# A change to a kernel

A Trainium2 kernel in Tile. Each change is traced through the code before it is run; then its result is given, and at the end why.

## The inputs

From the reference program:

~~~python
D_MODEL = 1024
BATCH = 1
SEQ = 2048
DEPTH = 2
N_EVEN = (DEPTH + 1) // 2
N_ODD = DEPTH // 2
NSA_HEADS = 8
NSA_KV_HEADS = 2
NSA_GROUP = NSA_HEADS // NSA_KV_HEADS
NSA_HEAD_DIM = 64
NSA_WIDTH = NSA_HEADS * NSA_HEAD_DIM
NSA_KV_WIDTH = NSA_KV_HEADS * NSA_HEAD_DIM
CMP_BLOCK = 32
CMP_STRIDE = 16
SLC_BLOCK = 64
SLC_TOPK = 8
WINDOW = 512
Q_BLOCK = 128
FORCE_BONUS = 1e4
NEG_INF = -1e30
SGU_GROUPS = 8
SGU_GROUP_DIM = 64
SGU_WIDTH = SGU_GROUPS * SGU_GROUP_DIM
SGU_CHUNK = 128
CONV_WIDTH = D_MODEL
CONV_KERNEL = 31
RMS_EPS = 1e-6
LN_EPS = 1e-5
EVEN_SPLIT_SIZES = (NSA_WIDTH, NSA_KV_WIDTH, NSA_KV_WIDTH, NSA_KV_WIDTH, NSA_KV_WIDTH,
                    NSA_KV_WIDTH, NSA_KV_WIDTH, 3 * NSA_HEADS, NSA_WIDTH,
                    SGU_WIDTH, SGU_WIDTH, SGU_WIDTH)
EVEN_IN_WIDTH = sum(EVEN_SPLIT_SIZES)
EVEN_MIX_WIDTH = NSA_WIDTH + SGU_WIDTH
kernel_name = "nsa_sgu_conformer_hybrid"
_first_inputs = setup_inputs
_narrow_inputs = setup_inputs
~~~

The reference program's inputs, by name, type and shape:

~~~text
x: float32 [1, 2048, 1024]
norm_pre: float32 [2, 1024]
norm_post: float32 [2, 1024]
even_w_in: float32 [1, 1024, 3352]
even_cmp_k_pe: float32 [1, 32, 64]
even_cmp_k_w1: float32 [1, 2048, 64]
even_cmp_k_w2: float32 [1, 64, 64]
even_cmp_v_pe: float32 [1, 32, 64]
even_cmp_v_w1: float32 [1, 2048, 64]
even_cmp_v_w2: float32 [1, 64, 64]
even_sgu_ln_g: float32 [1, 512]
even_sgu_ln_b: float32 [1, 512]
even_sgu_w: float32 [1, 8, 128, 128]
even_sgu_b: float32 [1, 8, 128]
even_w_out: float32 [1, 1024, 1024]
odd_w_in: float32 [1, 1024, 3072]
odd_dw_w: float32 [1, 31, 1024]
odd_dw_b: float32 [1, 1024]
odd_ln_g: float32 [1, 1024]
odd_ln_b: float32 [1, 1024]
odd_w_out: float32 [1, 1024, 1024]
~~~

## The kernel

This version passes the check below. Parts that the changes do not touch are left out, as marked.

~~~python
from contextlib import ExitStack
import concourse.bass as bass
import concourse.tile as tile
from concourse import mybir
from concourse.masks import make_identity
from concourse._compat import with_exitstack
F32 = mybir.dt.float32
F32R = mybir.dt.float32r
I32 = mybir.dt.int32
BF16 = mybir.dt.bfloat16
AF = mybir.ActivationFunctionType
ALU = mybir.AluOpType
AX = mybir.AxisListType
PSUM = bass.MemoryType.PSUM
DRAM = bass.MemoryType.DRAM
P = 128
S = 2048
D = 1024
KT = D // P
NT = S // P
HALF = 1024
NEG = -1e30
LOWEST = -3e38
PICKED = 1e30
TAPS = 31
RMS_EPS = 1e-6
LN_EPS = 1e-5
# ... lines 28 to 33 stand in the diff
        cuts[-2] = cuts[-1] - (cuts[-1] - cuts[-3]) // 2
    return list(zip(cuts, cuts[1:]))
class Halves:
    def __init__(self, parts):
        self.parts = parts
    def __getitem__(self, i):
        p, k, *rest = i
        return self.parts[k // 4][(p, k % 4, *rest)]
def merge(a, na, b, nb):
    ia = ib = 0
    while a is not None or b is not None:
        if b is None or (a is not None and ia * nb <= ib * na):
            if next(a, merge) is merge:
                a = None
            ia += 1
        else:
            if next(b, merge) is merge:
                b = None
            ib += 1
class Trunk:
    def __init__(self, ctx, tc, args):
        self.tc, self.nc, self.a, self.ctx = tc, tc.nc, args, ctx
        self.n = 0
        self.turns = 0
    def name(self, s):
        self.n += 1
        return f"{s}_{self.n}"
    def pool(self, ctx, name, bufs=1, space=None, side=None):
        kw = {} if space is None else {"space": space}
        if space is not DRAM:
            kw["reuse_waits"] = "tile"
        if side:
            kw["side"] = side
        return ctx.enter_context(self.tc.tile_pool(name=name, bufs=bufs, **kw))
    def tile(self, pool, shape, dt, tag, bufs=None):
        kw = {} if bufs is None else {"bufs": bufs}
        return pool.tile(shape, dt, name=self.name(tag), tag=tag, **kw)
    def split(self, hi, lo, src, hi_eng, lo_eng):
        if hi_eng is self.nc.scalar:
            self.nc.scalar.copy(hi, src)
        else:
            hi_eng.tensor_copy(hi, src)
        lo_eng.tensor_tensor(lo, src, hi.bitcast(F32), ALU.subtract)
    def rstd(self, pool, out, mean_sq, eps):
        v = self.nc.vector
        shape = list(out.shape)
        x = self.tile(pool, shape, F32, "rs_x", 2)
        i = self.tile(pool, shape, I32, "rs_i", 2)
        t = self.tile(pool, shape, F32, "rs_t", 2)
        v.tensor_scalar(x, mean_sq, eps, None, ALU.add)
        v.tensor_scalar(i, x.bitcast(I32), 1, None, ALU.logical_shift_right)
        v.tensor_scalar(out.bitcast(I32), i, -1, 0x5F3759DF, ALU.mult, ALU.add)
        v.tensor_scalar(x, x, -0.5, None, ALU.mult)
        for _ in range(3):
            v.tensor_tensor(t, out, out, ALU.mult)
            v.tensor_tensor(t, t, x, ALU.mult)
            v.scalar_tensor_tensor(out, t, 1.5, out, ALU.add, ALU.mult)
    def load_w(self, pool, pieces):
        nc = self.nc
        n = sum(p.shape[1] for p in pieces)
        raw = self.tile(pool, [P, KT, n], F32, "wraw", 1)
        o = 0
        for p in pieces:
            w = p.shape[1]
            nc.sync.dma_start(raw[:, :, o:o + w], p.rearrange("(k p) n -> p k n", p=P))
            o += w
        hi = self.tile(pool, [P, KT, n], F32R, "whi")
        lo = self.tile(pool, [P, KT, n], F32R, "wlo")
        self.split(hi, lo, raw, nc.scalar, nc.gpsimd)
        return hi, lo
    def dense_T(self, w, c0, hs):
        nc = self.nc
        whi, wlo = w
        outs = []
        for hhi, hlo in hs:
            o = self.tile(self.ps, [P, 512], F32, "A")
            for k in range(KT):
                wk = slice(c0, c0 + P)
                nc.tensor.matmul(o, whi[:, k, wk], hhi[:, k], start=(k == 0), stop=False)
                nc.tensor.matmul(o, whi[:, k, wk], hlo[:, k], start=False, stop=False)
                nc.tensor.matmul(o, wlo[:, k, wk], hhi[:, k], start=False, stop=(k == KT - 1))
            outs.append(o)
        return outs
    def dense_N(self, out, h, t0, w, c0, n):
        nc = self.nc
        whi, wlo = w
        hhi, hlo = h
        for k in range(KT):
            nc.tensor.matmul(out, hhi[:, k, t0:t0 + P], whi[:, k, c0:c0 + n],
                             start=(k == 0), stop=False)
            nc.tensor.matmul(out, hhi[:, k, t0:t0 + P], wlo[:, k, c0:c0 + n],
                             start=False, stop=False)
            nc.tensor.matmul(out, hlo[:, k, t0:t0 + P], whi[:, k, c0:c0 + n],
                             start=False, stop=(k == KT - 1))
    def load_rows(self, pool, rows, tags=None, tag="xin", bufs=4, pair_bufs=1):
# ... lines 129 to 135 stand in the diff
                x = pair[:, j % 2]
            self.nc.sync.dma_start(x, r)
            xs.append(x)
        return xs
    def normed_T(self, pool, xs, g, bufs, tags=("hhi", "hlo")):
        nc = self.nc
        n = 2 * KT // len(tags)
        parts = [self.tile(pool, [P, n, 512], F32R, t, bufs) for t in tags]
        hhi, hlo = parts if len(tags) == 2 else (Halves(parts[0:2]), Halves(parts[2:4]))
        ss = self.tile(pool, [P, 4], F32, "nss", 2)
        rs = self.tile(pool, [P, 4], F32, "nrs", 2)
        for j, x in enumerate(xs):
            junk = self.tile(pool, [P, D], BF16, "junk")
            nc.scalar.activation(junk, x, AF.Square, scale=1.0 / 32, accum_out=ss[:, j:j + 1])
        self.rstd(pool, rs, ss, RMS_EPS)
        for j, x in enumerate(xs):
            nc.vector.tensor_scalar(x, x, rs[:, j:j + 1], None, ALU.mult)
        for k in range(KT):
            pt = self.tile(self.ps, [P, 512], F32, "T", 2)
            for j in range(4):
                nc.tensor.transpose(pt[:, P * j:P * j + P], xs[j][:, P * k:P * k + P], self.ident)
            nc.scalar.activation(hhi[:, k], pt, AF.Copy, scale=g[:, k:k + 1])
            nc.vector.scalar_tensor_tensor(hlo[:, k], pt, g[:, k:k + 1], hhi[:, k].bitcast(F32),
                                           ALU.mult, ALU.subtract)
        return hhi, hlo
    def setup(self):
        nc, a = self.nc, self.a
        c = self.c = self.pool(self.ctx, "const")
        dr = self.dr = self.pool(self.ctx, "spill", 1, DRAM)
        self.q_d = dr.tile([2, 512, S], F32, name="q_d", tag="q_d")
        self.ksw_d = dr.tile([2, 256, S], F32, name="ksw_d", tag="ksw_d")
        self.vsw_d = dr.tile([S, 4, P], F32, name="vsw_d", tag="vsw_d")
        self.kvc_d = dr.tile([256, S], F32, name="kvc_d", tag="kvc_d")
# ... lines 169 to 182 stand in the diff
            self.nc.sync.dma_start(self.gpre[:, l], self.a["norm_pre"][l].rearrange("(k p) -> p k", p=P))
    def setup_sgu(self, pool):
        nc, a = self.nc, self.a
        wn = self.tile(pool, [P, D], F32, "xin", 4).rearrange("p (g j) -> p g j", g=8)
        nc.sync.dma_start(wn, a["even_sgu_w"][0].rearrange("g i j -> i g j"))
        nc.gpsimd.affine_select(out=wn, in_=wn, pattern=[[0, 8], [-1, P]], compare_op=ALU.is_ge,
                                fill=0.0, base=0, channel_multiplier=1)
        self.sw_hi = pool.tile([P, 8, P], F32R, name="sw_hi", tag="sw_hi")
        self.sw_lo = pool.tile([P, 8, P], F32R, name="sw_lo", tag="sw_lo")
        for q in range(2):
            pt = self.tile(self.ps, [P, 512], F32, "T", 2)
            for g in range(4):
                nc.tensor.transpose(pt[:, P * g:P * g + P], wn[:, 4 * q + g], self.ident)
            v = lambda t: t[:, 4 * q:4 * q + 4].rearrange("p g i -> p (g i)")
            self.split(v(self.sw_hi), v(self.sw_lo), pt, nc.scalar, nc.vector)
        self.sb = pool.tile([P, 8], F32, name="sb", tag="sb")
        nc.sync.dma_start(self.sb, a["even_sgu_b"][0].rearrange("g i -> i g"))
        self.sg = pool.tile([P, 2, 512], F32, name="sg", tag="sg")
        nc.sync.dma_start(self.sg[:, 0], a["even_sgu_ln_g"][0:1].partition_broadcast(P) if False
                          else a["even_sgu_ln_g"][0:1, :].to_broadcast([P, 512]))
        nc.sync.dma_start(self.sg[:, 1], a["even_sgu_ln_b"][0:1, :].to_broadcast([P, 512]))
    def project(self, half):
        nc, a = self.nc, self.a
        W = a["even_w_in"][0]
        t0 = half * HALF
        hp = self.hp
        col = lambda c0, n: W[:, c0:c0 + n]
        rows = lambda s: [a["x"][0, r:r + P, :] for r in range(s, s + 512, P)]
        x0 = self.load_rows(hp, rows(t0))
        wv = [self.load_w(self.wp, [col(C_V, 256)])]
        x1 = self.load_rows(hp, rows(t0 + 512), ("vhi", "vlo"))
        if half == 0:
            self.load_gpre()
        hs = [self.normed_T(hp, x, self.gpre[:, 0], 2) for x in (x0, x1)]
        if half == 0:
            self.setup_sgu(hp)
        def plain_T(w, c0, dst):
            for c, o in enumerate(self.dense_T(w, c0, hs)):
                st = self.tile(hp, [P, 512], F32, "stage", 4)
                nc.scalar.copy(st, o)
                nc.sync.dma_start(dst[:, t0 + 512 * c:t0 + 512 * c + 512], st)
        def split_T(w, c0, dst, f, scale):
            for c, o in enumerate(self.dense_T(w, c0, hs)):
                hi = self.tile(hp, [P, 512], F32R, "sthi", 2)
                lo = self.tile(hp, [P, 512], F32R, "stlo", 2)
                s = slice(t0 + 512 * c, t0 + 512 * c + 512)
                nc.scalar.mul(hi, o, scale)
                nc.vector.scalar_tensor_tensor(lo, o, scale, hi.bitcast(F32), ALU.mult, ALU.subtract)
                nc.sync.dma_start(dst[0, f:f + P, s], hi.bitcast(F32))
                nc.sync.dma_start(dst[1, f:f + P, s], lo.bitcast(F32))
        gvs = [self.tile(hp, [P, 4, 512], F32, "gv", 2) for _ in range(2)]
        wv.append(self.load_w(self.wp, [col(C_V + 256, 256)]))
        for i, w in enumerate(wv):
            for t in range(8):
                o = self.tile(self.ps, [P, 512], F32, "A")
                self.dense_N(o[:, :256], hs[t // 4], P * (t % 4), w, 0, 256)
                nc.scalar.activation(gvs[t // 4][:, t % 4, 256 * i:256 * i + 256], o[:, :256],
                                     AF.Gelu_apprx_tanh)
        w = self.load_w(self.wp, [col(C_KC, 256)])
# ... lines 242 to 244 left out
        for c in range(2):
# ... lines 246 to 248 left out
            rs = self.tile(hp, [P, 4], F32, "brs", 2)
            for t in range(4):
                st = self.tile(hp, [P, 6], F32, "bst", 2)
                nc.vector.bn_stats(st, gvs[c][:, t])
                nc.vector.bn_aggr(mv[:, t], st)
            self.rstd(hp, rs, mv[:, :, 1], LN_EPS)
            for t in range(4):
                v = gvs[c][:, t]
                nc.vector.tensor_scalar(v, v, mv[:, t, 0:1], rs[:, t:t + 1], ALU.subtract, ALU.mult)
                nc.vector.tensor_tensor(v, v, self.sg[:, 0], ALU.mult)
                nc.vector.tensor_tensor(v, v, self.sg[:, 1], ALU.add)
                self.split(vhi[:, t], vlo[:, t], v, nc.scalar, nc.vector)
            halves.append((vhi, vlo))
            if c == 0:
                w = self.load_w(self.wp, [col(C_KS, P), col(C_KW, P)])
                for ty in range(2):
                    split_T(w, P * ty, self.ksw_d, P * ty, 1.0)
            for g in range(8):
                o = self.tile(self.ps, [P, 512], F32, "A")
                for n, (wt, vt) in enumerate(((self.sw_hi, vhi), (self.sw_hi, vlo), (self.sw_lo, vhi))):
                    nc.tensor.matmul(o[:, :256], wt[:, g], vt[:, :, 64 * g:64 * g + 64],
                                     start=(n == 0), stop=(n == 2))
                nc.vector.tensor_scalar(gvs[c][:, :, 64 * g:64 * g + 64],
                                        o[:, :256].rearrange("p (n d) -> p n d", d=64),
                                        self.sb[:, g:g + 1], 0.5, ALU.add, ALU.mult)
        w = self.load_w(self.wp, [col(C_VS, P), col(C_VW, P + 24)])
        for t in range(8):
            o = self.tile(self.ps, [P, 512], F32, "A")
            self.dense_N(o[:, :280], hs[t // 4], P * (t % 4), w, 0, 280)
            kt = half * 8 + t
            st = self.tile(hp, [P, 4, P], F32R, "vstage", 2)
            self.split(st[:, :, 0:64], st[:, :, 64:128], o[:, :256].rearrange("p (y d) -> p y d", d=64),
                       nc.scalar, nc.vector)
            nc.sync.dma_start(self.vsw_d[P * kt:P * kt + P], st.bitcast(F32))
            nc.scalar.activation(self.gates[:, kt], o[:, 256:280], AF.Tanh, scale=0.5)
            nc.vector.tensor_scalar(self.gates[:, kt], self.gates[:, kt], 1.0, 0.25, ALU.add, ALU.mult)
        comp = self.compress(hp) if half == 1 else iter(())
        next(comp, None)
        for i in range(2):
            w = self.load_w(self.wp, [col(C_Q + 256 * i, 256)])
            for j in range(2):
                f = 256 * i + P * j
                split_T(w, P * j, self.q_d, f, 0.125)
                next(comp, None)
        for i in range(4):
            if i % 2 == 0:
                wu = self.load_w(self.wp, [col(C_U + P * i, 256)])
                wz = self.load_w(self.wp, [col(C_ZB + P * i, 256)])
            gu = []
            for c, o in enumerate(self.dense_T(wu, P * (i % 2), hs)):
                st = self.tile(hp, [P, 512], F32, "stage", 4)
                nc.scalar.activation(st, o, AF.Gelu_apprx_tanh)
                gu.append(st)
            for c, o in enumerate(self.dense_T(wz, P * (i % 2), hs)):
                st = gu[c]
                th = self.tile(hp, [P, 512], F32, "th", 2)
                nc.scalar.activation(th, o, AF.Tanh, scale=0.5)
                nc.vector.scalar_tensor_tensor(th, th, 1.0, o, ALU.add, ALU.mult)
                nc.vector.tensor_tensor(st, st, th, ALU.mult)
                pt = self.tile(self.ps, [P, 512], F32, "T", 2)
# ... lines 309 to 317 left out
        for i in range(2):
            w = self.load_w(self.wp, [col(C_ZA + 256 * i, 256)])
            for j in range(2):
                f = 256 * i + P * j
                for c, o in enumerate(self.dense_T(w, P * j, hs)):
                    st = self.tile(hp, [P, 512], F32, "stage", 4)
                    th = self.tile(hp, [P, 512], F32, "th", 2)
# ... lines 325 to 328 left out
    def compress(self, pool):
# ... lines 330 to 334 left out
        for ty, nm in enumerate(("k", "v")):
            w2 = self.tile(pool, [P, P], F32, "w2")
# ... lines 337 to 343 left out
            src = self.tile(pool, [P, S], F32, "vhi")
            nc.sync.dma_start(src, self.kvc_d[P * ty:P * ty + P, :])
            w1d = a[f"even_cmp_{nm}_w1"][0].rearrange("(l d) e -> d l e", d=64)
            for l in range(0, 32, 8):
                raw, bhi, blo = part(F32), part(F32R), part(F32R)
# ... lines 349 to 371 left out
            h = self.tile(pool, [P, P], F32, "hs")
            th = self.tile(pool, [P, P], F32, "cth")
# ... lines 374 to 378 left out
            o1 = self.tile(self.ps, [P, 512], F32, "A")
            nc.tensor.transpose(o1[:, :P], h, self.ident)
            hs = self.tile(pool, [P, P], F32, "cth")
            nc.scalar.copy(hs, o1[:, :P])
            o2 = self.tile(self.ps, [P, 512], F32, "A")
# ... lines 384 to 396 left out
    def attention_consts(self, c):
# ... lines 398 to 400 left out
        nc.gpsimd.affine_select(out=self.winm[:, :P], in_=self.winm[:, :P], pattern=[[1, P]],
                                compare_op=ALU.is_gt, fill=NEG, base=0, channel_multiplier=-1)
        nc.gpsimd.affine_select(out=self.winm[:, 512:], in_=self.winm[:, 512:], pattern=[[-1, P]],
                                compare_op=ALU.is_ge, fill=NEG, base=0, channel_multiplier=1)
        self.cmpm = c.tile([P, 248], F32, name="cmpm", tag="cmpm")
        nc.gpsimd.memset(self.cmpm, 0.0)
        nc.gpsimd.affine_select(out=self.cmpm, in_=self.cmpm, pattern=[[-16, 248]],
                                compare_op=ALU.is_ge, fill=NEG, base=16 * 120 - 31,
                                channel_multiplier=1)
        self.rowok = c.tile([P, 1], F32, name="rowok", tag="rowok")
        nc.gpsimd.memset(self.rowok, 1.0)
        nc.gpsimd.affine_select(out=self.rowok, in_=self.rowok, pattern=[[0, 1]],
                                compare_op=ALU.is_ge, fill=0.0, base=-31, channel_multiplier=1)
        self.bonus = c.tile([P, NT, 32], F32, name="bonus", tag="bonus")
        nc.gpsimd.memset(self.bonus, 0.0)
        for u in range(2):
            r = slice(64 * u, 64 * u + 64)
            nc.gpsimd.affine_select(out=self.bonus[r], in_=self.bonus[r], pattern=[[2, NT], [-1, 32]],
                                    compare_op=ALU.is_ge, fill=NEG, base=u, channel_multiplier=0)
            flat = self.bonus[r].rearrange("p t j -> p (t j)")
# ... lines 421 to 423 left out
    def load_q(self, qt):
        nc, ap = self.nc, self.ap_
        hi = self.tile(ap, [P, 8, P], F32R, "qhi", 3)
        lo = self.tile(ap, [P, 4, P], F32R, "qlo", 3)
        src = self.q_d[:, :, P * qt:P * qt + P].rearrange("y (h d) t -> y d h t", d=64)
# ... lines 429 to 433 left out
    def load_kv(self, c):
        nc = self.nc
        s = slice(512 * c, 512 * c + 512)
        src = self.ksw_d[:, :, s].rearrange("x (y g d) t -> x g d y t", g=2, d=64)
# ... lines 438 to 443 left out
    def scores(self, out, q, g, r, K, ks):
        nc = self.nc
        hi, lo = q
        rows = slice(64 * g, 64 * g + 64)
# ... lines 448 to 452 left out
    def stage_c(self, qt, g, q):
# ... lines 454 to 457 left out
        o = self.tile(self.ps, [P, 4, P], F32, "A", 3)
# ... lines 459 to 471 left out
        if qt >= 4:
            pad = self.tile(ap, [P, 132], F32, "pad", 2)
            tmp = self.tile(ap, [P, P], F32, "ctmp", 2)
            imp = self.tile(ap, [P, 32], F32, "imp", 2)
            half = self.tile(ap, [P, 33], F32, "half", 2)
# ... lines 477 to 479 left out
            acc = pad[:, 1:129]
# ... lines 481 to 498 left out
    def stage_s(self, qt, g, pair, q, bm, out):
# ... lines 500 to 510 left out
        for r in range(2):
            h = 2 * pair + r
            n = end - w0
            for i, (s, e) in enumerate(pieces(w0, end)):
                o = self.tile(self.ps, [P, 512], F32, "A", 3)
                self.scores(o[:, :e - s], q, g, h, self.K[:, 1], slice(s, e))
                m0 = 640 - n + s - w0
# ... lines 518 to 522 left out
                o = self.tile(self.ps, [P, 512], F32, "A", 3)
# ... lines 524 to 550 left out
    def stage_v(self, qt, g, pair, Pc, Ps, Pw):
# ... lines 552 to 559 left out
        def turn(i):
# ... lines 561 to 567 left out
            hi = self.tile(ap, [P, 512], F32R, "pth", 5)
            lo = self.tile(ap, [P, 512], F32R, "ptl", 5)
# ... lines 570 to 572 left out
            else:
                raw = self.tile(ap, [P, 512], F32, "ptr", 2)
# ... lines 575 to 580 left out
        for i in range(0, len(items) + LAG, 2):
# ... lines 582 to 584 left out
            if i >= 0:
                hi, lo = ready.pop(i)
# ... lines 587 to 593 left out
        late = (qt, g, pair) in self.units[-3:]
# ... lines 595 to 604 left out
    def attention(self):
# ... lines 606 to 609 left out
        def front(i):
# ... lines 611 to 613 left out
            if p == 0:
                if g == 0:
                    while loaded[0] <= qt // 4:
# ... lines 617 to 623 left out
        for i, (qt, g, p) in enumerate(units):
            if p == 0:
                front(i + 4)
            if i == len(units) - EARLY:
                early = self.wout_early()
            if i >= len(units) - EARLY:
                next(early, None)
# ... lines 631 to 633 left out
            if prev is None:
                for _ in s:
                    pass
# ... lines 637 to 641 left out
        for _ in self.stage_v(*prev):
            pass
    def wout_pieces(self, W, raws, places, which, w, lo):
        nc = self.nc
        w = w if w else {}
        for i in which:
            n, h = divmod(i, 2)
            w[n, h] = [self.tile(pool, [P, 4, 512], F32R, tag) for pool, tag in places[i]]
            pool, tag, *bufs = raws[i]
            raw = self.tile(pool, [P, 4, 512], F32, tag, *bufs)
            nc.sync.dma_start(raw, W[512 * h:512 * h + 512, 512 * n:512 * n + 512]
                              .rearrange("(k p) n -> p k n", p=P))
            self.split(*w[n, h], raw, nc.scalar, lo)
        return w
    def wout_early(self):
        nc = self.nc
        self.w1 = {(0, h): [self.tile(self.w1p, [P, 4, 512], F32R, f"w{h}{p}") for p in "hl"] for h in range(2)}
        for k in range(KT):
            hi, lo = (t[:, k % 4] for t in self.w1[0, k // 4])
            raw = self.tile(self.ap_, [P, 512], F32, "ptr", 2)
            nc.sync.dma_start(raw, self.a["even_w_out"][0][P * k:P * k + P, 0:512])
            self.split(hi, lo, raw, nc.scalar, nc.gpsimd)
            yield
    def out_project(self, lhs, w, gpost, scale, resid, write):
        nc, pool = self.nc, self.lp
        hhi, hlo = lhs
        ys = []
        for n in range(2):
            y = self.tile(self.ps, [P, 512], F32, "A")
            for k in range(KT):
                wh, wl = (part[:, k % 4] for part in w[n, k // 4])
                nc.tensor.matmul(y, hhi[:, k], wh, start=(k == 0), stop=False)
                nc.tensor.matmul(y, hhi[:, k], wl, start=False, stop=False)
                nc.tensor.matmul(y, hlo[:, k], wh, start=False, stop=(k == KT - 1))
            ys.append(y)
            yield
        x = self.tile(pool, [P, D], F32, "x", 5)
        nc.sync.dma_start(x, resid)
        ss = self.tile(pool, [P, 2], F32, "oss", 2)
        rs = self.tile(pool, [P, 1], F32, "ors", 2)
        junk = self.tile(pool, [P, D], BF16, "junk")
        t = self.tile(pool, [P, D], F32, "yn")
        for n, y in enumerate(ys):
            nc.scalar.activation(junk[:, 512 * n:512 * n + 512], y, AF.Square, scale=scale / 32,
                                 accum_out=ss[:, n:n + 1])
        nc.vector.tensor_tensor(ss[:, 0:1], ss[:, 0:1], ss[:, 1:2], ALU.add)
        self.rstd(pool, rs, ss[:, 0:1], RMS_EPS)
        for n, y in enumerate(ys):
            c = slice(512 * n, 512 * n + 512)
            nc.vector.scalar_tensor_tensor(t[:, c], y, rs, gpost[:, c], ALU.mult, ALU.mult)
        nc.gpsimd.tensor_tensor(x, x, t, ALU.add)
        nc.sync.dma_start(write, x)
        yield x
    def load_gpost(self, l, scale):
        g = self.tile(self.lp, [P, D], F32, "gpost")
        self.nc.sync.dma_start(g, self.a["norm_post"][l:l + 1, :].to_broadcast([P, D]))
        if scale != 1.0:
            self.nc.vector.tensor_scalar(g, g, scale, None, ALU.mult)
# ... lines 700 to 702 left out
    def out1(self, inner):
        nc, a, lp = self.nc, self.a, self.lp
        order = [5, 7, 6, 4, 1, 3, 2, 0, *range(8, NT)]
        slots = ("wraw", "whiA", "wloA")
        raws = {}
        def load(n):
# ... lines 709 to 711 left out
            raw = raws[n] = self.tile(lp, [P, 12, P], F32, slots[(n + 2) % 3])
            nc.sync.dma_start(raw[:, 0:8], self.ab_d[:, s:s + P].rearrange("(k p) t -> p k t", p=P))
            nc.sync.dma_start(raw[:, 8:12], self.za_d[:, s:s + P].rearrange("(k p) t -> p k t", p=P))
        load(0)
        load(1)
        w = self.wout_pieces(a["even_w_out"][0], [(lp, f"h{i}") for i in range(4, 8)],
                             [[(inner, f"w{i}h"), (inner, f"w{i}l")] for i in range(4)], (2, 3), self.w1, nc.gpsimd)
        for store in self.stores:
            store()
        gpost = self.load_gpost(0, 1.0)
        hs, xs = {}, []
        for n, i in enumerate(order):
            s = P * i
            load(n + 2)
            raw = raws.pop(n)
            nc.vector.tensor_tensor(raw[:, 0:4], raw[:, 0:4], raw[:, 8:12], ALU.mult)
            lhs = [self.tile(lp, [P, KT, P], F32R, "b4", 5) for _ in range(2)]
            self.split(*lhs, raw[:, 0:8], nc.scalar, nc.vector)
            done = n in (4, 8)
            if done:
                first, norm, xs = min(i for i, _ in xs), [x for _, x in sorted(xs, key=lambda e: e[0])], []
            *_, x = self.out_project(lhs, w, gpost, 1.0, a["x"][0, s:s + P, :], self.x1_d[s:s + P, :])
            xs.append((i, x))
# ... lines 735 to 747 stand in the diff
            o = 0
            for p in pieces:
                w = p.shape[1]
                nc.sync.dma_start(raw[:, :, o:o + w], p.rearrange("(k p) n -> p k n", p=P))
                o += w
            where, tag = ((pool, "A"), (inner, "B"))[i % 2]
            hi = self.tile(where, [P, KT, 256], F32R, "whi" + tag)
            lo = self.tile(where, [P, KT, 256], F32R, "wlo" + tag)
            self.split(hi, lo, raw, nc.scalar, nc.gpsimd)
# ... lines 757 to 770 stand in the diff
                zw[k] = load([W[:, 2 * D + P * k:2 * D + P * k + 256]])
        def zgate(k):
# ... lines 773 to 868 stand in the diff
        for i, nm in enumerate(("odd_ln_g", "odd_ln_b")):
            nc.sync.dma_start(cv[:, i], a[nm][0].rearrange("(k p) -> p k", p=P))
        self.hcv = self.tile(pool, [P, 2, KT], F32, "hcv")
# ... lines 872 to 880 stand in the diff
        b4 = lambda: self.tile(pool, [P, 4, 256], F32, "b4", 5)
        wide = lambda t: t[:, None, :].to_broadcast([P, 4, 256])
        if c < 2:
            Y = [self.tile(pool, [P, 4, 256], F32, "x", 5) for _ in range(2)]
# ... lines 885 to 896 stand in the diff
        def mean(s):
            o = self.tile(self.ps, [P, 512], F32, "T", 2)
            nc.tensor.matmul(o[:, :256], self.mean1, s[:, 0], start=True, stop=True)
            return o[:, :256]
        for q in range(2):
            load(Y[q], self.yc_d, q)
        yield
        s = b4()
        v.tensor_tensor(s, Y[0], Y[1], ALU.add)
        fold(s)
        m = mean(s)
        yield
        sq = []
        for y in Y:
            v.tensor_tensor(y, y, wide(m), ALU.subtract)
            sq.append(b4())
            nc.scalar.activation(sq[-1], y, AF.Square)
        nc.gpsimd.tensor_tensor(sq[0], sq[0], sq[1], ALU.add)
        yield
# ... lines 916 to 922 stand in the diff
        yield
        if c < 2:
            zs = [b4(), b4()]
        else:
            z = self.tile(pool, [P, 8, 256], F32, f"h{6 + c % 2}")
            zs = [z[:, 0:4], z[:, 4:8]]
        for q in range(2):
            load(zs[q], self.z_d, q)
        ts = []
        for q, y in enumerate(Y):
            v.tensor_tensor(y, y, wide(rs), ALU.mult)
            for i in range(4):
                k = 4 * q + i
                nc.scalar.activation(y[:, i], y[:, i], AF.Identity, scale=self.hcv[:, 0, k:k + 1],
                                     bias=self.hcv[:, 1, k:k + 1])
            ts.append(b4())
            nc.scalar.activation(ts[q], y, AF.Tanh)
        yield
        for y, t, z in zip(Y, ts, zs):
            v.scalar_tensor_tensor(y, t, 1.0, y, ALU.add, ALU.mult)
            nc.gpsimd.tensor_tensor(y, y, z, ALU.mult)
        yield
        hi, lo = (self.tile(pool, [P, KT, 256], F32R, f"h{2 * (c % 2) + i}") for i in range(2))
        for q, y in enumerate(Y):
            s = slice(4 * q, 4 * q + 4)
            self.split(hi[:, s], lo[:, s], y, nc.scalar, nc.gpsimd)
# ... lines 949 to 1012 stand in the diff
        c = self.pool(mid, "mid")
        self.Kc = c.tile([P, 2, P], F32R, name="Kc", tag="Kc")
        self.Vc = c.tile([P, 2, P], F32R, name="Vc", tag="Vc")
        self.gates = c.tile([P, NT, 24], F32, name="gates", tag="gates")
        with ExitStack() as ctx:
            self.ps = self.pool(ctx, "ps1", 4, PSUM)
            self.hp = self.pool(ctx, "hp")
            self.wp = self.pool(ctx, "wp", 2)
            for half in range(2):
                self.project(half)
        w1 = self.ctx.enter_context(ExitStack())
        self.w1p = self.pool(w1, "w1", side="right")
        with ExitStack() as ctx:
            kv = self.pool(ctx, "kv")
            self.V = {c: kv.tile([P, 4, 4, P], F32R, name=f"V{c}", tag=f"V{c}") for c in (3, 2, 1, 0)}
            self.K = kv.tile([P, 2, 2, S], F32R, name="K", tag="K")
            with ExitStack() as c1:
                self.ps = self.pool(c1, "psa", 4, PSUM)
                self.ap_ = self.pool(c1, "attn")
                self.attention_consts(self.ap_)
                self.attention()
        mid.close()
        self.tail(w1)
_INS = ["x", "norm_pre", "norm_post", "even_w_in", "even_cmp_k_pe", "even_cmp_k_w1", "even_cmp_k_w2",
        "even_cmp_v_pe", "even_cmp_v_w1", "even_cmp_v_w2", "even_sgu_ln_g", "even_sgu_ln_b",
        "even_sgu_w", "even_sgu_b", "even_w_out", "odd_w_in", "odd_dw_w", "odd_dw_b", "odd_ln_g",
        "odd_ln_b", "odd_w_out"]
@with_exitstack
def trunk_kernel(ctx: ExitStack, tc: tile.TileContext, args):
    Trunk(ctx, tc, args).run()
def kernel(**inputs):
    import numpy as np
# ... lines 1045 to 1048 left out
    for name in _INS:
        v = np.ascontiguousarray(inputs[name])
        arrays[f"in_{name}_dram"] = v
        args[name] = nc.dram_tensor(f"in_{name}_dram", v.shape, mybir.dt.from_np(v.dtype),
                                    kind="ExternalInput").ap()
    args["out"] = nc.dram_tensor("out_0_dram", (1, S, D), F32, kind="ExternalOutput").ap()
# ... lines 1055 to 1058 left out
~~~

## The check

Each version is built for the chip and then run in the instruction-level simulator with its race detector on. The run must end, and the outputs must be finite and agree with the reference within bounds. A version can fail by a data race, a semaphore race, a deadlock, NaN or inf, wrong values, a read of memory that it has not written, or a refusal by the build. The simulator fills memory that was never written with NaN and refuses most reads of bytes that still belong to an earlier tile. Tile gives a tile its slot at its first write; tiles of one tag take their slots in the order in which the code first writes them, while other ready work may be reordered; a deadlock over slots is found when the kernel is built.

## Change 1, to the kernel above

~~~diff
--- before.py
+++ after.py
@@ -28,6 +28,8 @@
 C_Q, C_KC, C_VC, C_KS, C_VS, C_KW, C_VW, C_G, C_ZA, C_U, C_V, C_ZB = (
     0, 512, 640, 768, 896, 1024, 1152, 1280, 1304, 1816, 2328, 2840)
 EARLY = 12
+PACE = 3.6, 1.8
+ON_POOL = (1, 4, 6), (1, 4)
 def pieces(a, b):
     cuts = [*range(a, b, 512), b]
     if len(cuts) > 2 and cuts[-1] - cuts[-2] < 256:
@@ -129,7 +131,7 @@
         xs = []
         for j, r in enumerate(rows):
             if tags is None:
-                x = self.tile(pool, [P, D], F32, tag, bufs)
+                x = self.tile(pool, [P, D + 32] if tag == "y" else [P, D], F32, tag, bufs)[:, :D]
             else:
                 if j % 2 == 0:
                     pair = self.tile(pool, [P, 2, D], F32, tags[j // 2], pair_bufs)
@@ -169,14 +171,12 @@
         self.za_d = dr.tile([512, S], F32, name="za_d", tag="za_d")
         self.ab_d = dr.tile([D, S], F32, name="ab_d", tag="ab_d")
         self.x1_d = dr.tile([S, D], F32, name="x1_d", tag="x1_d")
-        self.y_d = dr.tile([D, 8, 256], F32, name="y_d", tag="y_d")
-        self.yc_d = dr.tile([D, 8, 256], F32, name="yc_d", tag="yc_d")
-        self.z_d = dr.tile([D, 8, 256], F32, name="z_d", tag="z_d")
-        self.dwr_d = dr.tile([D, 47], F32, name="dwr_d", tag="dwr_d")
-        self.same = c.tile([P, 16], F32, name="same", tag="same")
+        self.yc_d = dr.tile([D, S], F32, name="yc_d", tag="yc_d")
+        self.z_d = dr.tile([D, S], F32, name="z_d", tag="z_d")
+        self.taps = c.tile([P, KT, TAPS], F32, name="taps", tag="taps")
+        self.cb = c.tile([P, KT], F32, name="cb", tag="cb")
         self.ident = c.tile([P, P], F32, name="ident", tag="ident")
         make_identity(nc, self.ident)
-        nc.vector.tensor_reduce(self.same, self.ident.rearrange("q (j c) -> q c j", c=16), AX.X, ALU.add)
         self.gpre = c.tile([P, 2, KT], F32, name="gpre", tag="gpre")
     def load_gpre(self):
         for l in range(2):
@@ -735,13 +735,10 @@
             if done:
                 hs[first // 4] = self.normed_T(lp, norm, self.gpre[:, 1], 1, self.chunk_tags(first // 4))
         return [hs[0], hs[1]]
-    def layer1_in(self, inner, half, hs, conv=None):
+    def layer1_in(self, inner, half, hs, early):
         nc, a, pool = self.nc, self.a, self.lp
         W = a["odd_w_in"][0]
-        m0 = half * P
-        by_phase = lambda t, c: t[:, :, 64 * c:64 * c + 64].rearrange("q p m -> q m p")
-        flat = lambda t: t.rearrange("q (m p) -> q m p", p=8)
-        self.piece = getattr(self, "piece", 0)
+        t0 = half * HALF
         def load(pieces):
             i, self.piece = self.piece, self.piece + 1
             raw = self.tile(pool, [P, KT, 256], F32, "wraw")
@@ -757,14 +754,28 @@
             return hi, lo
         def gated(k):
             w = load([W[:, i * D + P * k:i * D + P * k + P] for i in range(2)])
-            yt = self.tile(pool, [P, 8, P], F32, "b4", 5)
+            if early is None or k >= 5 and half:
+                y = self.tile(self.late_conv, [P, HALF + 32], F32, "y", 3)
+            else:
+                y = self.tile(early, [P, HALF + 32], F32, "y", 4)
+            if half:
+                nc.scalar.copy(y[:, 0:32], self.hist[:, k])
+            else:
+                nc.gpsimd.memset(y[:, 0:32], 0.0)
             th = self.tile(pool, [P, 2, 512], F32, "b4", 5)
-            for c, o in enumerate(self.dense_T(w, P, hs)):
+            for c in range(2):
+                o, = self.dense_T(w, P, hs[c:c + 1])
                 nc.scalar.activation(th[:, c], o, AF.Tanh, scale=0.5)
-            for c, o in enumerate(self.dense_T(w, 0, hs)):
-                nc.vector.scalar_tensor_tensor(by_phase(yt, c), flat(th[:, c]), 1.0, flat(o),
+                self.beat()
+            for c in range(2):
+                o, = self.dense_T(w, 0, hs[c:c + 1])
+                nc.vector.scalar_tensor_tensor(y[:, 32 + 512 * c:544 + 512 * c], th[:, c], 1.0, o,
                                                ALU.add, ALU.mult)
-            nc.sync.dma_start(self.y_d[P * k:P * k + P, :, m0:m0 + P], yt)
+                self.beat()
+            if not half:
+                nc.scalar.copy(self.hist[:, k], y[:, HALF:])
+            e = "p" if k in ON_POOL[half] else "v"
+            self.work[e].append(self.conv(k, half, y, early, e))
         zw = {}
         def zload(k):
             if k < KT and k not in zw:
@@ -773,96 +784,78 @@
             zload(k)
             zload(k + 2)
             w = zw.pop(k)
-            st = [self.tile(pool, [P, 8, P], F32, "b4", 5) for _ in range(2)]
+            st = [self.tile(pool, [P, 2, 512], F32, "b4", 5) for _ in range(2)]
             for c in range(2):
                 th = self.tile(pool, [P, 2, 512], F32, "b4", 5)
                 for j in range(2):
                     o, = self.dense_T(w, P * j, hs[c:c + 1])
                     nc.scalar.activation(th[:, j], o, AF.Tanh, scale=0.5)
-                    nc.vector.scalar_tensor_tensor(by_phase(st[j], c), flat(th[:, j]), 1.0, flat(o),
-                                                   ALU.add, ALU.mult)
+                    nc.vector.scalar_tensor_tensor(st[j][:, c], th[:, j], 1.0, o, ALU.add, ALU.mult)
+                    self.beat()
                     yield
             for j in range(2):
-                nc.sync.dma_start(self.z_d[P * (k + j):P * (k + j) + P, :, m0:m0 + P], st[j])
+                nc.sync.dma_start(self.z_d[P * (k + j):P * (k + j) + P, t0:t0 + HALF],
+                                  st[j].rearrange("p c t -> p (c t)"))
         for k in range(KT):
             gated(k)
-            if conv and k:
-                conv(k - 1)
+        yield
         for k in range(0, KT, 2):
             yield from zgate(k)
     def load_hs(self, conv):
         rows = lambda s: [self.x1_d[r:r + P, :] for r in range(s, s + 512, P)]
         xs = (self.load_rows(self.lp, rows(HALF), tag="x", bufs=5),
-              self.load_rows(conv, rows(HALF + 512), ("yraw", "yraw"), pair_bufs=2))
+              [x[:, :D] for x in self.load_rows(conv, rows(HALF + 512), tag="y")])
         return [self.normed_T(self.lp, x, self.gpre[:, 1], 1, self.chunk_tags(c)) for c, x in enumerate(xs)]
     def conv_setup(self, c):
         nc, a = self.nc, self.a
-        nq = 47
+        nc.sync.dma_start(self.cb, a["odd_dw_b"][0].rearrange("(k p) -> p k", p=P))
         dwn = self.tile(c, [P, D], F32, "xin", 4)[:TAPS]
         nc.sync.dma_start(dwn, a["odd_dw_w"][0])
-        rev = self.tile(c, [TAPS, nq], F32, "rev")
-        nc.gpsimd.memset(rev, 0.0)
-        nc.gpsimd.affine_select(out=rev, in_=rev, pattern=[[1, nq]], compare_op=ALU.not_equal,
-                                fill=1.0, base=-37, channel_multiplier=1)
-        dwr = self.tile(c, [P, KT, nq], F32, "dwr")
+        o = self.tile(self.ps, [P, 512], F32, "A")
         for k in range(KT):
-            o = self.tile(self.ps, [P, 512], F32, "A")
-            nc.tensor.matmul(o[:, :nq], dwn[:, P * k:P * k + P], rev, start=True, stop=True)
-            nc.scalar.mul(dwr[:, k], o[:, :nq], 0.5)
-        nc.sync.dma_start(self.dwr_d.rearrange("(k p) q -> p k q", p=P), dwr)
-    def conv_bias(self, pool, tmp):
+            nc.tensor.matmul(o[:, 32 * k:32 * k + TAPS], dwn[:, P * k:P * k + P], self.ident[:TAPS, :TAPS],
+                             start=True, stop=True)
+        for k in range(KT):
+            nc.scalar.mul(self.taps[:, k], o[:, 32 * k:32 * k + TAPS], 0.5)
+    def conv(self, k, half, y, pool, eng):
         nc = self.nc
-        b = self.tile(tmp, [P, KT], F32, "cb_in")
-        nc.sync.dma_start(b, self.a["odd_dw_b"][0].rearrange("(k p) -> p k", p=P))
-        out = self.tile(pool, [P, 8, KT], F32, "cb")
-        o = self.tile(self.ps, [P, 512], F32, "A")
-        for g in range(8):
-            sel = self.tile(tmp, [P, 8, 16], F32, "cb_sel", 2)
-            nc.vector.tensor_copy(sel, self.ident[:, None, 16 * g:16 * g + 16].to_broadcast([P, 8, 16]))
-            nc.tensor.matmul(o[:, 8 * g:8 * g + 8], sel.rearrange("q p c -> q (p c)"), b, start=True, stop=True)
-        nc.scalar.copy(out.rearrange("q g k -> q (g k)"), o[:, :64])
-        self.cb = out
-    def conv(self, pool, k):
-        nc = self.nc
-        nq = 47
-        wt = self.tile(pool, [P, 8, 40], F32, "wt")
-        for p in range(8):
-            nc.sync.dma_start(wt[16 * p:16 * p + 16], self.dwr_d[P * k:P * k + P, 7 - p:nq - p]
-                              .rearrange("(g c) q -> c g q", c=16))
-        wh = self.tile(pool, [P, 8, 40], F32R, "wh", 2)
-        wl = self.tile(pool, [P, 8, 40], F32R, "wl", 2)
-        self.split(wh, wl, wt, nc.vector, nc.vector)
-        cols = lambda t, g: t[:, g].bitcast(F32)[:, :, None].to_broadcast([P, 40, 16])
-        chan = self.same[:, None, :].to_broadcast([P, 40, 16])
-        shape = lambda t: t.rearrange("q j (x c) -> q (j x) c", c=16)
-        by_row = lambda d, p: d[P * k:P * k + P, p, :].rearrange("(g c) m -> c g m", c=16)
-        raw = self.tile(pool, [P, 8, 260], F32, "yraw", 2)
-        nc.gpsimd.memset(raw[:, :, 0:4], 0.0)
-        for p in range(8):
-            nc.sync.dma_start(raw[16 * p:16 * p + 16, :, 4:], by_row(self.y_d, p))
-        hi = self.tile(pool, [P, 8, 260], F32R, "yhi")
-        lo = self.tile(pool, [P, 8, 260], F32R, "ylo")
-        for g2 in range(0, 8, 2):
-            s2 = slice(g2, g2 + 2)
-            self.split(hi[:, s2], lo[:, s2], raw[:, s2], nc.scalar, nc.vector)
-            o = self.tile(self.ps, [P, 2, 256], F32, "A")
-            for i in range(2):
-                g = g2 + i
-                ch = self.tile(pool, [P, 5, P], F32R, "ch", 2)
-                cl = self.tile(pool, [P, 5, P], F32R, "cl", 2)
-                nc.vector.tensor_tensor(shape(ch), cols(wh, g), chan, ALU.mult)
-                nc.vector.tensor_tensor(shape(cl), cols(wl, g), chan, ALU.mult)
-                n = 0
-                for j in range(5):
-                    s = slice(4 - j, 260 - j)
-                    for w, y in ((ch, hi), (ch, lo), (cl, hi)):
-                        nc.tensor.matmul(o[:, i], w[:, j], y[:, g, s], start=(n == 0), stop=(n == 14))
-                        n += 1
-            for i in range(2):
-                g = g2 + i
-                nc.scalar.activation(raw[:, g, 4:], o[:, i], AF.Identity, bias=self.cb[:, g, k:k + 1])
-        for p in range(8):
-            nc.sync.dma_start(by_row(self.yc_d, p), raw[16 * p:16 * p + 16, :, 4:])
+        win = lambda j: y[:, 2 + j:2 + j + HALF]
+        w = lambda j: self.taps[:, k, j:j + 1]
+        b = self.cb[:, k:k + 1]
+        if eng == "v":
+            acc = self.tile(self.ps, [P, HALF], F32, "acc", 1)
+            nc.vector.tensor_scalar(acc, win(0), w(0), b, ALU.mult, ALU.add)
+            yield
+            for j in range(1, TAPS):
+                out = acc
+                if j == TAPS - 1:
+                    out = self.tile(self.late_conv, [P, HALF], F32, "cout", 1)
+                nc.vector.scalar_tensor_tensor(out, win(j), w(j), acc, ALU.mult, ALU.add)
+                if j < TAPS - 1:
+                    yield
+        else:
+            out = self.tile(pool, [P, HALF], F32, "cacc", 1)
+            nc.scalar.activation(out, win(0), AF.Identity, scale=w(0), bias=b)
+            for j in range(1, TAPS):
+                t = self.tile(pool, [P, HALF], F32, "prod", 2)
+                nc.scalar.activation(t, win(j), AF.Copy, scale=w(j))
+                nc.gpsimd.tensor_tensor(out, out, t, ALU.add)
+                if j < TAPS - 1:
+                    yield
+        nc.sync.dma_start(self.yc_d[P * k:P * k + P, HALF * half:HALF * half + HALF], out)
+        yield
+    def pump(self, nv, np):
+        for e, n in (("v", nv), ("p", np)):
+            q = self.work[e]
+            while n > 0 and q:
+                if next(q[0], self) is self:
+                    q.pop(0)
+                else:
+                    n -= 1
+    def beat(self):
+        self.beats += 1
+        nv, np = (int(r * self.beats) - int(r * (self.beats - 1)) for r in PACE)
+        self.pump(nv, np)
     def layer1_consts(self):
         nc, a, pool = self.nc, self.a, self.lp
         cv = self.tile(pool, [P, 2, KT], F32, "cv")
@@ -872,9 +865,6 @@
         nc.vector.tensor_scalar(self.hcv, cv, 0.5, None, ALU.mult)
         self.mean1 = self.tile(pool, [P, P], F32, "mean1")
         nc.gpsimd.memset(self.mean1, 1.0 / D)
-    def chunk2(self, d, c, q):
-        h, p = c // 4, 2 * (c % 4)
-        return d[512 * q:512 * q + 512, p:p + 2, P * h:P * h + P].rearrange("(k c) p m -> c k p m", c=P)
     def gated_norm(self, c, slots, hand):
         nc, pool = self.nc, self.lp
         v = nc.vector
@@ -885,12 +875,9 @@
         else:
             y = self.tile(slots[0], [P, 8, 256], F32, slots[1])
             Y = [y[:, 0:4], y[:, 4:8]]
-        h, p = c // 4, 2 * (c % 4)
         def load(dst, src, q):
-            for i in range(4):
-                r = P * (4 * q + i)
-                nc.sync.dma_start(dst[:, i].rearrange("c (p m) -> c p m", p=2),
-                                  src[r:r + P, p:p + 2, P * h:P * h + P])
+            nc.sync.dma_start(dst, src[512 * q:512 * q + 512, 256 * c:256 * c + 256]
+                              .rearrange("(i c) t -> c i t", c=P))
         def fold(s):
             v.tensor_tensor(s[:, 0:2], s[:, 0:2], s[:, 2:4], ALU.add)
             v.tensor_tensor(s[:, 0], s[:, 0], s[:, 1], ALU.add)
@@ -916,7 +903,7 @@
         fold(sq[0])
         var = mean(sq[0])
         yield
-        rs = self.tile(self.w2, [P, 256], F32, "lrs", 2)
+        rs = self.tile(self.w2, [P, 256], F32, "lrs", 1)
         v.tensor_scalar(rs, var, LN_EPS, None, ALU.add)
         v.reciprocal(rs, rs)
         nc.scalar.sqrt(rs, rs)
@@ -949,64 +936,68 @@
         hand[c] = hi, lo
         yield
     def out2(self, c, i, lhs, w, gpost):
-        rows = lambda d: d.rearrange("(m p) d -> p m d", p=8)
-        h, p = c // 4, 2 * (c % 4) + i
-        tok = lambda d: rows(d)[p, P * h:P * h + P, :]
+        s = 256 * c + P * i
+        tok = lambda d: d[s:s + P, :]
         ts = slice(P * i, P * i + P)
         return self.out_project([t[:, :, ts] for t in lhs], w, gpost, 0.5, tok(self.x1_d), tok(self.a["out"][0]))
     def tail(self, w1):
         with ExitStack() as ctx:
-            self.ps = self.pool(ctx, "ps2", 6, PSUM)
+            self.ps = self.pool(ctx, "ps2", 4, PSUM)
             lp = self.lp = self.pool(ctx, "late")
             with ExitStack() as c1:
                 hs = self.out1(self.pool(c1, "o1", side="right"))
             w1.close()
             inner = self.pool(ctx, "l1", side="right")
             self.layer1_consts()
-            with ExitStack() as c2:
-                self.conv_bias(lp, self.pool(c2, "cbs", side="right"))
-            for _ in self.layer1_in(inner, 0, hs):
-                pass
+            self.work, self.beats, self.piece = {"v": [], "p": []}, 0, 0
+            cl = self.late_conv = self.pool(ctx, "conv_l", side="right")
+            self.hist = cl.tile([P, KT, 32], F32, name="hist", tag="hist")
             c2 = ctx.enter_context(ExitStack())
             cp = self.pool(c2, "conv", side="right")
-            z = self.layer1_in(inner, 1, self.load_hs(cp), lambda k: self.conv(cp, k))
+            for _ in self.layer1_in(inner, 0, hs, cp):
+                pass
+            z = self.layer1_in(inner, 1, self.load_hs(cp), cp)
             step = lambda g, n=1: [next(g, None) for _ in range(n)]
-            step(z, 2)
-            self.conv(cp, KT - 1)
+            step(z, 3)
+            while self.work["p"]:
+                self.pump(1, 1)
             c2.close()
             wp = self.w2 = self.pool(ctx, "w2", side="right")
             n = 8
             hand = {}
-            own = [None] * 2 + [(lp, "wraw"), (inner, "whiB"), (inner, "wloB"), (lp, "h4"), (lp, "h5"), (lp, "wraw")]
+            own = [None] * 2 + [(lp, "wraw"), (lp, "h4"), (lp, "h5")] * 2
             ln = [self.gated_norm(c, own[c], hand) for c in range(n)]
-            places = [[(wp, f"w{i}h"), (wp, f"w{i}l")] for i in range(3)] + [[(lp, "whiA"), (lp, "wloA")]]
+            places = [[(wp, f"w{i}h"), (wp, f"w{i}l")] for i in range(2)] + [[(inner, "whiB"), (inner, "wloB")], [(lp, "whiA"), (lp, "wloA")]]
             zs = lambda: step(z)
             l = lambda c: c < n and step(ln[c])
             step(z, 4)
             l(0), zs(), l(0), zs(), l(0), l(1), l(1), zs()
             wout = lambda which, w=None: self.wout_pieces(self.a["odd_w_out"][0], [(lp, "wraw")] * 4, places, which, w, self.nc.vector)
-            w = wout(range(3))
+            w = wout(range(2))
             l(0), l(1), zs(), l(0), l(1), zs(), l(0), l(1), zs(), l(0), l(1), zs()
-            wout([3], w)
+            wout([2], w)
             gpost = self.load_gpost(1, 0.5)
             l(2), zs(), l(1), zs(), l(2), zs(), zs()
+            wout([3], w)
             l(0), l(2), l(2), l(3), l(3), l(4)
             for c in range(n):
                 t = [self.out2(c, i, hand[c], w, gpost) for i in range(2)]
-                step(t[0])
+                beat = lambda: self.pump(3, 0)
+                step(t[0]), beat()
                 l(c + 2)
                 l(c + 1)
                 l(c + 3)
+                step(t[1]), beat()
+                l(c + 2)
+                if c:
+                    l(c + 4)
+                step(t[0]), beat()
                 step(t[0])
-                l(c + 2)
-                step(t[0])
-                step(t[1])
                 l(c + 3)
                 l(c + 2)
-                step(t[1])
+                step(t[1]), beat()
                 l(c + 4)
                 step(t[1])
-                l(c + 5)
     def run(self):
         self.setup()
         mid = self.ctx.enter_context(ExitStack())
~~~

### Trace

1. The hunks, in order.
- Constants: `PACE`, `ON_POOL`.
- `load_rows`: tag "y" becomes `[P, D + 32]`.
- `setup`: `yc_d` and `z_d` become `[D, S]`; `taps` and `cb` are new; `same`, `y_d`, `dwr_d` go.
- `layer1_in`/`gated`: `y` tiles, `hist`, beats, and `conv` generators queued in `self.work`.
- `zgate`: flat `st`, new `z_d` slice, and a `yield` after the gated loop.
- `load_hs`, `conv_setup`: tag "y"; `taps` come from one PSUM "A" tile.
- `conv`, `pump`, `beat`: PSUM tag "acc", SBUF tags "cout", "cacc", "prod".
- `gated_norm`, `out2`: token-order slices; "lrs" gets 1 buffer.
- `tail`: ps2 bufs 6 to 4, pool `conv_l`, new `own` and `places`, new step order.

2. PSUM banks in ps2. "A" takes 4 banks, "T" 2, and "acc" `[P, 1024]` F32 is 4 KiB, so 2 banks. The total is 8, which fits. Each VectorE tap after the first reads one PSUM tensor (`acc`) and one SBUF tensor (`win(j)`). The Trainium skill, "PSUM — Partial Sum Buffer", allows VectorE at most one PSUM tensor input and bars GpSimd from PSUM. The GpSimd add uses only "cacc" and "prod", both in SBUF.

3. `conv_setup`. Eight single matmuls with `start=True` write columns 32k to 32k+30 of one bank. Each start clears bits, not data, and nothing accumulates. The reads cover exactly those columns. The old `rev` put tap j at column 37-j, and `nc.scalar.mul` gave the factor 0.5. The new `win(j)` for token t is `y` column 2+j+t, which is token t-30+j, a causal window. The last read is column 1055 of 1056. The call site is left out.

4. Queues. Half 0: VectorE takes k = 0, 2, 3, 5, 7 and GpSimd takes 1, 4, 6. Half 1: VectorE takes 0, 2, 3, 5, 6, 7 and GpSimd takes 1, 4. A "v" generator yields 1 + 29 + 1 = 31 times. A "p" generator yields 29 + 1 = 30 times. The exhausting `next` costs no count. `gated` gives 4 beats per k and `zgate` 4 per pair, so a half has 48 beats.

5. Half 0, slots of "y" in `cp` (4 buffers). `y4` is first written before beat 17, and conv0 starts at beat 5. Budget by beat 16 is int(57.6) - int(14.4) = 43, so conv0 is fully traced and `y0` is free.
- `y5` (before beat 21) needs a slot, taken here as that of `y1`. conv1 starts at beat 9 and has int(36) - int(14.4) = 22 of 30 steps traced. The memset is on GpSimd, the engine of the remaining adds. The remaining adds need only `y1`, "prod" and "cacc", and ready work may be reordered, so no cycle follows.
- `y6` (before beat 25) needs one too, taken here as that of `y2`. VectorE has 86 - 14 = 72 steps, covering conv0 and conv2 (62).
- `y7` (before beat 29) needs one too, taken here as that of `y3`. 100 - 14 = 86 of 93 steps are traced, and the rest depends on nothing later.

6. End of half 0, beat 48. VectorE has 172 - 14 = 158 steps against 155 needed, so the queue is empty. GpSimd has 86 - 14 = 72 steps: conv1 30, then conv4 (queued after beat 20, and conv1 ends near beat 25), then 12 steps of conv6. `load_hs` writes four more "y" tiles, and one of them needs the slot of `y6`. The conv6 remainder is traced later but depends only on `y6`, "prod" and "cacc". Its "prod" tiles wait on no later tile, so this again rests on reordering and forms no cycle.

7. Half 1, VectorE budget. conv0 is queued after beat 52, where the count is int(187.2) = 187. By beat 96 the count is int(345.6) = 345, so 158 steps are available. Six generators need 186. Five finish (155), and conv7 gets 3 steps. The `while self.work["p"]` loop adds `pump(1, 1)` steps, counted next.

8. GpSimd budget in half 1. At beat 48 the count is 86. conv6 needs 18 more steps, up to count 104 near beat 58. conv1 and conv4 need 60 more, up to 164. `step(z, 3)` ends at beat 82, count int(147.6) = 147. So 17 steps remain, plus one pump that pops the generator: 18 extra VectorE steps. conv7 then has 3 + 18 = 21 of 31 steps when `z` is exhausted.

9. Are `cp` tiles used after `c2.close()`? At beat 82 VectorE has 295 - 187 = 108 steps, and 126 after the loop. Generators 0, 2, 3 (93 steps) read `cp` tiles and are done. k = 5, 6, 7 read `late_conv` tiles with 3 buffers. That closes it.

10. When is `yc_d` for half 0 read? It is fully traced by beat 58, before `l(0)`. For half 1, rows 896 to 1023 are written by the final step of conv7, which needs 10 more steps. Chunk 4 covers columns 1024 to 1279, and its first step runs `load(Y[q], self.yc_d, q)` for q = 0, 1, rows 0 to 1023. The line `l(0), l(2), l(2), l(3), l(3), l(4)` runs that step before the `for c` loop. Between beat 96 and that line nothing pumps: `zs()` on an exhausted generator does nothing, and `pump(3, 0)` appears only inside the loop.

11. Recount with the exact schedule. `z` yields 1 + 16 times. `step(z, 3)` covers beats 49 to 82. `step(z, 4)` reaches 86, three `zs()` reach 89, four reach 93, and the last three useful ones reach 96. VectorE total: 108 + 18 + (345 - 295) = 176 of 186. Is the queue ever empty so that budget is lost? Loss would only widen the gap. The recount for the GpSimd loop: 147 - 86 = 61 steps against 78, leaving 17, with the pop on the 18th pump. The gap of 10 stands.

12. Does the first `next` of `ln[4]` contain the load? The printed body shows no `yield` before `for q in range(2): load(...)`, and the lines between come from the diff, which shows none. So the read of `yc_d[896:1024, 1024:1280]` is traced before the `dma_start` that writes it, which comes at the fourth `pump(3, 0)` of c = 0. Dependencies follow trace order, so the read precedes the write and gets never-written DRAM. The later write is ordered after it as write-after-read, so no race arises.

13. Remaining places. `hist[:, k]` is written in half 0 before half 1 reads it. "lrs" with one buffer is written in step 4 and last read in step 5 of each chunk, and `l(0)` and `l(1)` interleave in that order. `z_d` is complete at beat 96. The SBUF total cannot be formed from the printed lines.

14. Weighing. The early load for chunk 4 is certain on every schedule. A slot deadlock in steps 5 and 6 or an SBUF overflow is possible but not shown. The load reads bytes of `yc_d` never written, which fill with NaN. The first event is the unwritten read, so the forecast is a read of unwritten memory, with NaN in the output as the close alternative.

Verdict before the run: it reads memory that it has not written, or goes out of bounds (chance of passing: 5 in 100).

### Result

The version deadlocked.

~~~text
DeadlockException: Deadlock detected!
Tile h4_4312_22793 (needed by I-22794, InstDMACopy from kernel.py::879) is waiting for a slot of tag 'h4' of pool 'late' (bufs=1); all of that tag's slots are held by h4_4234_22270.
Tile h5_4344_23002 (needed by I-23003, InstDMACopy from kernel.py::879) is waiting for a slot of tag 'h5' of pool 'late' (bufs=1); all of that tag's slots are held by h5_4237_22279.
Tile wraw_4228_22249 (needed by I-22250, InstDMACopy from kernel.py::652) is waiting for a slot of tag 'wraw' of pool 'late' (bufs=1); all of that tag's slots are held by wraw_4219_22139.
Tile x_4326_22889 (needed by I-22890, InstDMACopy from kernel.py::679) is waiting for a slot of tag 'x' of pool 'late' (bufs=5); all of that tag's slots are held by x_4249_22400, x_4262_22471, x_4282_22612, x_4294_22680, x_4314_22821.
Tile junk_4265_22475 (needed by I-22477, InstActivation from kernel.py::685) is waiting for a slot of tag 'junk' of pool 'late' (bufs=1); all of that tag's slots are held by junk_4252_22404.
Tile A_4270_22500 (needed by I-22501, InstMatmult from kernel.py::673) is waiting for a slot of tag 'A' of pool 'ps2' (bufs=4); all of that tag's slots are held by A_4238_22282, A_4244_22327, A_4248_22372, A_4258_22437.
Tile h0_4272_22529 (needed by I-22531, InstTensorCopy from kernel.py::75) is waiting for a slot of tag 'h0' of pool 'late' (bufs=1); all of that tag's slots are held by h0_4229_22253.
Tile h6_4373_23194 (needed by I-23195, InstDMACopy from kernel.py::879) is waiting for a slot of tag 'h6' of pool 'late' (bufs=1); all of that tag's slots are held by h6_4309_22776.
Tile h2_4304_22738 (needed by I-22740, InstTensorCopy from kernel.py::75) is waiting for a slot of tag 'h2' of pool 'late' (bufs=1); all of that tag's slots are held by h2_4240_22314.
Tile h7_4400_23387 (needed by I-23388, InstDMACopy from kernel.py::879) is waiting for a slot of tag 'h7' of pool 'late' (bufs=1); all of that tag's slots are held by h7_4341_22985.
[cut]
~~~

## Trying a fix

In the cut message, `wraw_4228`, the raw of `wout([3], w)`, waits for `wraw_4219`. Counting `self.name` calls makes 4219 chunk 2's `y`, first written by the earlier `l(2)`. That `y` lives until chunk 2's split into `h0_4272`, which waits for `h0_4229`, chunk 0's result. `out2` of chunk 0 releases it only after multiplying by `w[1, 1]`, which needs 4228: a cycle. The change set it off by moving `wout([3], w)` behind `l(2)`. The raw needs a slot that no pending chunk holds. `h4` is 8 KiB too, and chunk 3 takes it only later; this keeps the new order. Steps 10 to 12 also hold: chunk 4's load precedes conv7's store. Its two steps must follow the fourth `beat()` of c = 0.

~~~diff
--- before.py
+++ after.py
@@ -973,5 +973,5 @@
             step(z, 4)
             l(0), zs(), l(0), zs(), l(0), l(1), l(1), zs()
-            wout = lambda which, w=None: self.wout_pieces(self.a["odd_w_out"][0], [(lp, "wraw")] * 4, places, which, w, self.nc.vector)
+            wout = lambda which, w=None: self.wout_pieces(self.a["odd_w_out"][0], [(lp, "wraw")] * 3 + [(lp, "h4")], places, which, w, self.nc.vector)
             w = wout(range(2))
             l(0), l(1), zs(), l(0), l(1), zs(), l(0), l(1), zs(), l(0), l(1), zs()
@@ -980,5 +980,5 @@
             l(2), zs(), l(1), zs(), l(2), zs(), zs()
             wout([3], w)
-            l(0), l(2), l(2), l(3), l(3), l(4)
+            l(0), l(2), l(2), l(3), l(3)
             for c in range(n):
                 t = [self.out2(c, i, hand[c], w, gpost) for i in range(2)]
@@ -998,4 +998,6 @@
                 step(t[1]), beat()
                 l(c + 4)
+                if not c:
+                    l(4)
                 step(t[1])
     def run(self):
~~~

The raw in `h4` waits only for matmuls already traced, and its split frees the slot before chunk 3. Chunk 4 still gets eight steps. Ten conv7 steps remain and four beats give twelve, so the store precedes the load. Both tags keep their size. The risks are a fault in left-out lines, such as the call of `conv_setup`, another cycle behind the cut message, or a race. The recount of "b4", "T" and "lrs" shows no further cycle, so a pass is likely. Chance of passing: 80 in 100.

The patched version passed the check.

The run confirms that the patched version builds and passes in the simulator; it was not run on a chip. The patch cures the slot cycle and keeps the late `wout([3], w)`. It gives up chunk 4's early load. No run tested the move of `l(4)` alone. "already traced" presumes the unprinted tags of `chunk_tags`.

## Why change 1 failed

The rule comes from the check's description: a tile takes its slot at its first write, and tiles of one tag are first written in code order. A one-buffer tag therefore deadlocks when its holder's last use depends on the tile that waits for the slot.

In the original kernel `wout([3], w)` ran before the first `l(2)`, so its raw tile had "wraw" ahead of chunk 2's `Y`.

On a chip. The build stops while the instructions are being ordered, so no program exists and nothing reaches a chip.

The trace in hindsight. Step 1 listed "new `own` and `places`, new step order", but no step followed the "wraw" slot in `tail`. Step 14 weighed a deadlock only "in steps 5 and 6" and ranked a read at run time first. A slot cycle is met at build, before any read runs.

Listing the first writes of "wraw" around the moved call, which are `wout([2], w)`, chunk 2's `Y`, then `wout([3], w)`, and following the last read of `Y` would have shown it. All of these lines are printed.

The early read of `yc_d` in steps 10 to 12 recounts correctly at 176 of 186 steps, but the build stopped before it could run. The patched version moves that load behind the store, and no run shows the read by itself.

Step 13 is off by one: "lrs" is written in a chunk's fifth step and last read in its sixth. Its conclusion holds. Step 13 also says `z_d` is complete at beat 96, but the stores for k = 6 and 7 stand after the last `yield` of `zgate` and are traced by the next `zs()`. That `zs()` pumps nothing and comes before any read of those columns.

To carry over. When a change moves the first write or the last use of a tile, list the first writes of its tag in code order. For each tile that must wait, follow the last uses of the tiles that hold the tag's slots to see whether they depend on the waiting tile, and do this before ranking run-time faults.
